# A change to a kernel

A Trainium2 kernel in raw Bass. Each change is traced through the code before it is run; then its result is given, and at the end why.

## The inputs

From the reference program:

~~~python
D_MODEL = 1024
BATCH = 1
SEQ = 512
DEPTH = 1
DEC_BATCH = 1
DEC_SEQ = 32
PAST_LEN = 256
CHUNK = 64
SSM_EXPAND = 2
D_INNER = SSM_EXPAND * D_MODEL
SSM_HEAD_DIM = 64
SSM_HEADS = D_INNER // SSM_HEAD_DIM
SSM_GROUPS = 8
SSM_HPG = SSM_HEADS // SSM_GROUPS
D_STATE = 128
SSM_CONV = 4
CONV_DIM = D_INNER + 2 * SSM_GROUPS * D_STATE
HEAD_DIM = 64
N_HEADS = D_MODEL // HEAD_DIM
N_KV_HEADS = 4
Q_PER_KV = N_HEADS // N_KV_HEADS
WINDOW = 128
PREV_CHUNKS = WINDOW // CHUNK
ROT_DIM = HEAD_DIM // 4
ROPE_THETA = 500000.0
D_FF = ((8 * D_MODEL // 3 + 255) // 256) * 256
FFN_CONV = 3
NORM_EPS = 1e-6
_IN_WIDTHS = (D_INNER, CONV_DIM, SSM_HEADS, N_HEADS * HEAD_DIM, N_KV_HEADS * HEAD_DIM, N_KV_HEADS * HEAD_DIM, 2 * D_MODEL)
IN_SPLITS = tuple(sum(_IN_WIDTHS[:i + 1]) for i in range(len(_IN_WIDTHS) - 1))
IN_WIDTH = sum(_IN_WIDTHS)
kernel_name = 'hybrid_ssd_swa_sink_convffn_stream_step'
~~~

The reference program's inputs, by name, type and shape:

~~~text
x_prompt: float32 [1, 512, 1024]
x_sample: float32 [1, 32, 1024]
cache_k: float32 [1, 1, 128, 4, 64]
cache_v: float32 [1, 1, 128, 4, 64]
state_ssm: float32 [1, 1, 32, 64, 128]
state_conv: float32 [1, 1, 3, 4096]
state_ffn_conv: float32 [1, 1, 2, 2816]
c_prompt: float32 [1, 1024]
c_sample: float32 [1, 1024]
w_ada: float32 [1, 1024, 6144]
b_ada: float32 [1, 6144]
norm_mix_pre: float32 [1, 1024]
norm_mix_post: float32 [1, 1024]
w_in: float32 [1, 1024, 9760]
ssm_conv_w: float32 [1, 4, 4096]
ssm_conv_b: float32 [1, 4096]
ssm_dt_bias: float32 [1, 32]
ssm_a_log: float32 [1, 32]
ssm_d: float32 [1, 32]
ssm_norm: float32 [1, 2048]
attn_sinks: float32 [1, 16]
w_ssm_out: float32 [1, 2048, 1024]
w_att_out: float32 [1, 1024, 1024]
w_out: float32 [1, 1024, 1024]
norm_ffn_pre: float32 [1, 1024]
norm_ffn_post: float32 [1, 1024]
w_ffn_in: float32 [1, 1024, 5632]
ffn_conv_w: float32 [1, 3, 2816]
ffn_conv_b: float32 [1, 2816]
w_ffn_out: float32 [1, 2816, 1024]
~~~

## The kernel

This version passes the check below. Parts that the changes do not touch are left out, as marked.

~~~python
from contextlib import ExitStack
import concourse.bass as bass
import numpy as np
from concourse import mybir
F32 = mybir.dt.float32
F32R = mybir.dt.float32r
ALU = mybir.AluOpType
ACT = mybir.ActivationFunctionType
AX = mybir.AxisListType
P = 128
D = 1024
KB = D // P
T, S = 512, 32
# ... lines 14 to 18 left out
GROUPS, HPG, HD, NS = 8, 4, 64, 128
GT = 6
KV, CH, WIN = 4, 64, 128
KEYS = WIN + CH
FT = 22
# ... lines 24 to 27 left out
SCAN = [(128 * c, 128) for c in range(T // 128)] + [(S0, S)]
RAW_SLOTS, HL_SLOTS = 3, 2
# ... lines 30 to 35 stand in the diff
RANGES = [(0, T, 0), (S0, S, 1)]
def halves(ap):
# ... lines 38 to 40 left out
def bcast_mid(ap, n):
    return ap.unsqueeze(2).to_broadcast((ap.shape[0], ap.shape[1], n))
def build_layer(nc, i, o, scratch):
    top = ExitStack()
    def sb(stack, name, shape, dt=F32, side=None):
        return stack.enter_context(nc.sbuf_tensor(name, shape, dt, side=side))
    def sems(stack, names):
        return [stack.enter_context(nc.semaphore(n)) for n in names.split()]
    with top:
        psum = top.enter_context(nc.psum_tensor("psum", [P, 8, 512], F32))
        ident = sb(top, "ident", [P, P])
        ones = sb(top, "ones", [P, P])
        consts = sb(top, "consts", [P, 2])
        eps_c, one_c = consts[:, 0:1], consts[:, 1:2]
        vecs = sb(top, "vecs", [P, 4, KB])
# ... lines 56 to 63 stand in the diff
        w_lo = [sb(top, f"w_lo{n}", [P, KB, P], F32R) for n in range(HL_SLOTS)]
        hp_hi = sb(top, "hp_hi", [P, KB, TW], F32R)
        hp_lo = sb(top, "hp_lo", [P, KB, TW], F32R)
        def slot(s):
            return psum[:, 2 * s:2 * s + 2, 0:HW]
        class Stream:
            def __init__(self, stack, tag, sources, base, ready, following):
                self.own, self.src, self.base = len(sources), sources + following, base
                self.raw_ready, self.hl_ready = (RAW_SLOTS, HL_AHEAD) if ready else (0, 0)
                self.landed = sems(stack, " ".join(f"{tag}_landed{n}" for n in range(RAW_SLOTS)))
                self.hi_done, self.lo_done, self.used = sems(stack, f"{tag}_hi {tag}_lo {tag}_used")
# ... lines 75 to 94 left out
            def split_hi(self, act, n):
# ... lines 96 to 99 left out
                if n in self.wait_free:
                    sem, count = self.wait_free[n]
# ... lines 102 to 139 left out
        def chain(sem):
            count = [0]
            def link(eng, ins):
                count[0] += 1
# ... lines 144 to 164 stand in the diff
        QK = NK + NQ
        DT, V0, G0 = QK, QK + 1, QK + 3
        NCH = G0 + GT
        w = Stream(top, "b", [i["w_qkv"][n] for n in range(G0)] + [group_chunk(n) for n in range(GT)],
# ... lines 169 to 178 stand in the diff
            c_th = sb(st, "c_th", [P, KB, 2])
# ... lines 180 to 190 left out
            (in_x0, in_x1, in_cc, in_c, c_s, ada_done, row_s, turn_s, sq_s, root_s, dve_s, h_s, hi_s, sq_used, const_s,
# ... lines 192 to 198 stand in the diff
                @block.sync
                def _(sp):
                    sp.dma_start(c_in[:], i["c"]).then_inc(in_cc, 16)
                    for n in range(2):
                        rows = slice(CHUNK * n, CHUNK * (n + 1))
                        sp.dma_start(x[:, rows, :], i["x"][:, rows, :]).then_inc(in_x[n], 16)
                    sp.dma_start(ident[:], i["ident"]).then_inc(in_c, 16)
                    sp.dma_start(consts[:], i["consts"]).then_inc(in_c, 16)
                    sp.dma_start(vecs[:], i["vecs"]).then_inc(in_c, 16)
# ... lines 208 to 231 stand in the diff
                        if t % CHUNK == 0:
                            act.wait_ge(in_x[t // CHUNK], 16)
# ... lines 234 to 236 left out
                    w.split_hi(act, 0)
# ... lines 238 to 246 stand in the diff
                        act.wait_ge(xr_s, t + 1)
                        if t >= 2:
                            act.wait_ge(lo_s, t - 1)
                        for (a, b, s) in ((0, T, 0), (S0, TW, 1)):
                            ins = act.activation(h[t % 2][:, a:b], xr[t % 2][:, a:b], ACT.Identity, bias=mod[:, t, s:s + 1],
# ... lines 252 to 254 left out
                        act.activation(hp_hi[:, t, :], h[t % 2][:], ACT.Copy).then_inc(hi_s, 1)
# ... lines 256 to 272 stand in the diff
                        dve.wait_ge(add_s, t)
                    w.split_lo(dve, 0)
                    dve.wait_ge(root_s, 1)
                    link(dve, dve.reciprocal(rstd[:], rstd[:]))
# ... lines 277 to 280 left out
                    scaled(0)
# ... lines 282 to 290 stand in the diff
                        if c == 0:
                            w.split_lo(dve, 1)
                        for t in range(first, first + CHUNK):
# ... lines 294 to 304 left out
                def _(pe):
# ... lines 306 to 350 stand in the diff
            w.block = FIRST * KB
            del w_hi[HL_SLOTS:], w_lo[HL_SLOTS:]
        with ExitStack() as loop_st:
# ... lines 354 to 386 left out
            class Values:
                def evac_turned(self, act, kv):
                    n, m, bank, u = self.n, 2 * self.n, self.bank + kv % 2, KV * self.turn_no + kv
# ... lines 390 to 395 left out
                def turn(self, pe, kv):
                    n, m, bank = self.n, 2 * self.n, self.bank + kv % 2
                    pe.wait_ge(self.pn_s, 2 * KV * self.turn_no + 2 * kv + 2)
                    if kv >= 2:
                        pe.wait_ge(self.pe_s, KV * self.turn_no + kv - 1)
                    for par in range(2):
                        pe.transpose(psum[:, bank, par * P:par * P + m], sc[0:m, 2 * kv + par, 0:WIN], ident[0:m, 0:m])
                        mm = pe.transpose(psum[0:n, bank, 256 + par * P:256 + par * P + m], sc[0:m, 2 * kv + par, WIN:WIN + n],
                                          ident[0:m, 0:m])
                    mm.then_inc(self.pt_s, 1)
# ... lines 406 to 428 left out
            class SampleAttention(Values):
# ... lines 430 to 435 left out
                def scores(self, pe, kv):
# ... lines 437 to 441 left out
                    for par in range(2):
                        rows = slice(64 * par, 64 * par + 64)
# ... lines 444 to 477 left out
            class PromptAttention(Values):
# ... lines 479 to 511 left out
                def exps(self, act, pair):
# ... lines 513 to 516 left out
                    for kv in range(2):
                        for par in range(2):
                            u = 4 * pair + 2 * kv + par
                            act.activation(sc[:, u, k0:KEYS], psum[:, 6 + par, KEYS * kv + k0:KEYS * kv + KEYS], ACT.Exp,
                                           bias=nmx[:, u:u + 1], scale=HD ** -0.5, accum_out=sm[:, u:u + 1])
# ... lines 522 to 533 left out
            with ExitStack() as st:
# ... lines 535 to 537 left out
                zeros = sb(st, "zeros", [P, 256])
# ... lines 539 to 541 left out
                v_sb = sb(st, "v_sb", [P, 5, 256])
# ... lines 543 to 553 left out
                ada_g1 = [sb(st, f"ada_g{n}", [P, KB, ADA_W]) for n in range(2)]
# ... lines 555 to 565 left out
                vt_s, v_s, row_done, row_s, turn_s, bias_s = sems(st, "b_vt b_v b_rowdone b_row b_turn b_bias")
# ... lines 567 to 569 left out
                with nc.Block(no_gpsimd_drain=True) as block:
                    @block.sync
                    def _(sp):
# ... lines 573 to 592 left out
                        def load_block(p, n, j):
                            ks = slice(KB // 2 * j, KB // 2 * (j + 1))
                            sp.dma_start(ada_g1[n][:, ks, :], i["w_ada"][(SHIFT2, GATE1)[p] + n, :, ks, :]).then_inc(ada_in[p], 16)
                        for n in range(RAW_SLOTS + EARLY, NCH):
# ... lines 597 to 605 left out
                            if j < QK:
                                sp.wait_ge(rope_s, j + 1)
                                r = qk_rot[j % 2]
                                if j < NK:
                                    for a in range(2):
                                        rows, kv = slice(64 * a, 64 * a + 64), 2 * j + a
# ... lines 612 to 623 left out
                        sp.dma_start(o["v_s"][WIN - S:WIN, :], v_sb[0:S, 4, :]).then_inc(copy_s, 16)
# ... lines 625 to 637 left out
                        sp.dma_start(scratch["att"][:, :, S0:TW], oc[:, :, 0:S]).then_inc(sample_out, 16)
                    @block.gpsimd
                    def _(pool):
                        pool.memset(zeros[:], 0.0).then_inc(init_s, 1)
# ... lines 642 to 646 left out
                            w.split_lo(pool, n)
# ... lines 648 to 657 stand in the diff
                            if n == AT + 3:
                                at.evac_out(act)
                            act.wait_ge(w.used, n + 1)
                            if n < QK:
                                if n >= 2:
                                    act.wait_ge(rope_s, n - 1)
                                act.activation(halves(qk[n % 2][:]), prod(n), ACT.Copy).then_inc(evac_s, 1)
                            elif n == DT:
                                act.wait_ge(in_s, 80)
                                act.activation(halves(dt_v[:]), psum[0:32, 2 * (n % 2):2 * (n % 2) + 2, 0:HW], ACT.Identity,
                                               bias=dt_par[:, 0:1]).then_inc(evac_s, 1)
# ... lines 669 to 671 left out
                                act.wait_ge(e_s, 2)
# ... lines 673 to 679 stand in the diff
                                if n == G0:
                                    act.wait_ge(acs_s, 1)
                                    for ci, (c0, L) in enumerate(SCAN):
                                        act.activation(edt[:, c0:c0 + L], acs[:, c0:c0 + L], ACT.Exp, scale=-1.0,
                                                       bias=acs[:, c0 + L - 1:c0 + L]).then_inc(sc_s, 1)
# ... lines 685 to 691 stand in the diff
                                    at.evac_turned(act, 1)
# ... lines 693 to 696 left out
                    def _(dve):
                        link = chain(dve_s)
                        dve.wait_ge(in_s, 80)
                        link(dve, dve.tensor_scalar(gp_all[:, :, 0:GP_CTX], gp_all[:, :, 0:GP_CTX], 0.5, None, ALU.mult))
                        for n in range(QK):
# ... lines 702 to 710 left out
                            dve.tensor_tensor(qk_rot[n % 2][:], qk_rot[n % 2][:], t_cos[n % 2][:], ALU.add).then_inc(rope_s, 1)
# ... lines 712 to 716 left out
                        link(dve, dve.scalar_tensor_tensor(out=dt[:], in0=dt_v[:], scalar=0.0, in1=dt_l[:], op0=ALU.max, op1=ALU.add))
                        link(dve, dve.tensor_scalar(da[:], dt[:], a_exp[:], -1.0, ALU.mult, ALU.mult))
                        for c0, L in SCAN:
                            ins = dve.tensor_tensor_scan(acs[:, c0:c0 + L], ones[0:32, 0:L], da[:, c0:c0 + L], 0.0,
                                                         ALU.mult, ALU.add)
                        ins.then_inc(acs_s, 1)
# ... lines 723 to 729 stand in the diff
                        for ci, (c0, L) in enumerate(SCAN):
                            ins = dve.tensor_copy(tok_all[0:L, :, ci, :, :],
# ... lines 732 to 738 stand in the diff
                        at.maxima(dve)
                        at.normalise(dve)
                    @block.tensor
                    def _(pe):
                        for n in range(NCH):
                            if n >= 2:
                                pe.wait_ge(evac_s, n - 1)
                            for k in range(KB):
                                if n >= EARLY:
                                    w.multiply(pe, slot(n % 2), hp_hi[:, k, :], hp_lo[:, k, :], k == 0, k == KB - 1)
                                if V0 < n <= G0 and k == 3:
# ... lines 750 to 758 stand in the diff
                                    pe.wait_ge(rope_s, QK - 1)
# ... lines 760 to 773 stand in the diff
                                    pe.wait_ge(bias_s, 1)
# ... lines 775 to 778 left out
                                if u in (0, 1, 3, 5):
                                    at.turn(pe, (u + 1) // 2)
                                elif u == 7:
                                    at.values(pe)
# ... lines 783 to 798 stand in the diff
            with ExitStack() as st:
# ... lines 800 to 816 left out
                (conv_s, tap_s, th_s, silu_s, eb_s, cdec_s, tr_s, xd_s, bt_s, w_s, xt_s, dif_s, dece_s, y_s, ds_s,
                 ye_s, hst_s, evac_s, yout_s, gout_s, acsb_s, dve_s, h0_s, cbe_s, cout_s, ctx_s, last_in) = sems(st, names)
# ... lines 819 to 976 left out
                def scan_output(dve, g, c):
# ... lines 978 to 981 left out
                    for t in range(2):
                        ins = dve.scalar_tensor_tensor(out=y[:, t, c0:c0 + L], in0=cv[:, 2 + t, c0:c0 + L],
# ... lines 984 to 986 left out
                def scan_state(dve, g, c):
# ... lines 988 to 993 left out
                    for r in range(HPG):
                        ins = dve.scalar_tensor_tensor(out=h_[:, r, :], in0=h_[:, r, :], scalar=e_b[:, r, c0 + L - 1:c0 + L],
# ... lines 996 to 1002 left out
                def dve_group(dve, g, link):
                    at.turn_no = g
                    def taps(t, ks):
                        if ks[0] == 1:
                            dve.wait_ge(tap_s, 4 * g + t + 1)
                        for k in ks:
                            ins = dve.scalar_tensor_tensor(
# ... lines 1010 to 1286 left out
        with ExitStack() as st:
# ... lines 1288 to 1597 left out
            mod_row = sb(st, "mod_row_o", [P, 2, ADA_W])
            with ExitStack() as ms:
                w_hi += [sb(ms, f"wt_hi{n}", [P, KB, P], F32R) for n in range(4)]
                w_lo += [sb(ms, f"wt_lo{n}", [P, KB, P], F32R) for n in range(4)]
                ada = [sb(ms, f"ada_o{n}", [P, KB // 2, ADA_W]) for n in range(4)]
# ... lines 1603 to 1618 left out
                (add_s, ev_s, sqo_s, oss_s, sqx_s, ssx_s, root_s, x_s, h_s, hhi_s, dve_s, hlo_s) = sems(
                    ms, "o_add o_ev o_sqo o_oss o_sqx o_ssx o_root o_x o_h o_hhi o_dve o_hlo")
# ... lines 1621 to 1627 stand in the diff
                        def load_ada(p):
                            if p >= 4:
                                sp.wait_ge(row_done, p // 2 - 1)
                            sp.dma_start(ada[p % 4][:], i["w_ada"][SCALE2 + p // 2][:, KB // 2 * (p % 2):KB // 2 * (p % 2 + 1), :]).then_inc(
                                in_ada[p % 4], 16)
# ... lines 1633 to 1683 left out
                    def _(act):
                        def out_tile(h, m):
                            e = OUT.index((h, m))
                            bank = 2 * (m % 2) + h
# ... lines 1688 to 1693 left out
                            act.activation(sqo[e % 2], psum[:, bank, 0:HW], ACT.Square).then_inc(sqo_s, 1)
                            act.activation(half_of(mrg[:, m, :], h), psum[:, bank, 0:HW], ACT.Copy).then_inc(ev_s, 1)
                        def root_of(bank, h):
                            act.activation(half_of(rs, h), psum[:, bank, 0:HW], ACT.Sqrt, bias=eps_c, scale=1.0 / D).then_inc(root_s, 1)
# ... lines 1698 to 1703 left out
                        def square(c):
                            h, t = divmod(c, KB)
                            act.wait_ge(x_s, c + 1)
# ... lines 1707 to 1717 stand in the diff
                            act.activation(half_of(hq_hi[:, t, :], h), tmp[c % 3][:, 0:HW], ACT.Copy).then_inc(hhi_s, 1)
# ... lines 1719 to 1723 left out
                        out_tile(1, 1)
# ... lines 1725 to 1731 stand in the diff
                        w.split_hi(act, F0 + 2)
                        square(1)
# ... lines 1734 to 1740 stand in the diff
                        square(5)
# ... lines 1742 to 1756 left out
                        out_root(1)
# ... lines 1758 to 1768 stand in the diff
                    def _(dve):
                        link = chain(dve_s)
                        def add_out(h, m):
# ... lines 1772 to 1776 left out
                            dve.tensor_tensor(total, sqo[(e - 1) % 2] if m == 1 else total, sqo[e % 2], ALU.add).then_inc(add_s, 1)
                        def reciprocal(count, bank, h):
                            dve.wait_ge(root_s, count)
                            link(dve, dve.reciprocal(psum[:, bank, 0:HW], half_of(rs, h)))
                        def residual(c):
# ... lines 1782 to 1785 left out
                            for c0, L, g in HALF_RANGES[h]:
                                ins = dve.scalar_tensor_tensor(out=mrg[:, t, c0:c0 + L], in0=mrg[:, t, c0:c0 + L],
# ... lines 1788 to 1811 left out
                        for t in range(5, 8):
# ... lines 1813 to 1819 stand in the diff
                        modulated(0)
# ... lines 1821 to 1837 left out
                    def _(pe):
# ... lines 1839 to 1847 left out
                        def row_steps(p):
# ... lines 1849 to 1857 stand in the diff
                            for k in range(KB):
# ... lines 1859 to 1865 left out
                        for m in range(2, KB):
# ... lines 1867 to 1877 left out
                            if m == 3:
                                x_squares(0)
# ... lines 1880 to 1889 stand in the diff
                            f, up = divmod(n, 2)
                            return 2 * (2 * up + f % 2)
                        for n in range(4):
# ... lines 1893 to 1905 left out
                            elif n == 2:
                                for c in range(10, 16):
# ... lines 1908 to 1914 stand in the diff
                                w.half(pe, psum[:, ffn_bank(n) + 1, 0:HW], F0 + n, k, hq_hi, hq_lo, 1, w.used)
# ... lines 1916 to 1918 left out
            tile_s, = sems(st, "z_tile")
            wide_hi = sb(st, "wide_hi", [P, FT - KB, TW], F32R)
            wide_lo = sb(st, "wide_lo", [P, FT - KB, TW], F32R)
            with ExitStack() as ms:
# ... lines 1923 to 1926 left out
                (in_s, fe_s, fcv_s, fth_s, fsl_s, ff_s, fhi_s, flo_s, fst_s, dve_s, z_s, o_s) = sems(
# ... lines 1928 to 1936 left out
                with nc.Block(no_gpsimd_drain=True) as block:
# ... lines 1938 to 1980 left out
                    def _(dve):
                        link = chain(dve_s)
# ... lines 1983 to 2024 left out
            with ExitStack() as ms:
# ... lines 2026 to 2033 left out
                LAST = KB - 1
                with nc.Block(no_gpsimd_drain=True) as block:
# ... lines 2036 to 2057 left out
                    def _(act):
                        n = 3
                        for m in range(LAST):
# ... lines 2061 to 2067 left out
                            act.activation(halves(fo[:, m, :]), slot(m % 2), ACT.Copy).then_inc(ev_s, 1)
# ... lines 2069 to 2073 left out
                        for p, (c0, L, bank, sbank) in enumerate(PARTS):
                            act.wait_ge(part_s, p + 1)
                            act.activation(sq[1][:, c0:c0 + L], psum[:, bank, 0:L], ACT.Square).then_inc(sq7_s, 1)
# ... lines 2077 to 2082 left out
                            act.activation(rs0[:, c0:c0 + L], psum[:, sbank, 0:L], ACT.Sqrt, bias=eps_c, scale=1.0 / D).then_inc(root_s, 1)
                    @block.vector
                    def _(dve):
                        link = chain(dve_s)
                        def gated(t):
                            for c0, L, g in RANGES:
# ... lines 2089 to 2095 stand in the diff
                            dve.tensor_tensor(sq_sum[:], sq[0][:] if t == 1 else sq_sum[:], sq[t % 2][:], ALU.add).then_inc(add_s, 1)
                            dve.wait_ge(add_s, t)
# ... lines 2098 to 2100 left out
                        for p, (c0, L, _, sbank) in enumerate(PARTS):
# ... lines 2102 to 2105 left out
                            for t in range(KB):
# ... lines 2107 to 2109 left out
                                else:
                                    link(dve, dve.tensor_tensor(f, f, psum[:, sbank, 0:L], ALU.mult))
                                    dve.tensor_tensor(y, y, f, ALU.add).then_inc(y_s, 1)
                    @block.tensor
                    def _(pe):
                        for m in range(1, LAST):
                            if m >= 2:
                                pe.wait_ge(ev_s, m - 1)
                            for k in range(FT):
# ... lines 2119 to 2127 stand in the diff
                            return pe.matmul(psum[:, sbank, 0:L], ones[:], src[:, c0:c0 + L], start=first, stop=not first)
                        for p, (c0, L, bank, _) in enumerate(PARTS):
                            for k in range(FT):
                                n, kk = divmod(LAST * FT + k, KB)
                                if p == 0 and kk == 0:
# ... lines 2133 to 2154 left out
def kernel(**inputs):
# ... lines 2156 to 2165 left out
    at = np.cumsum([0, inner, conv_dim, n_heads, 1024, 256, 256, 2048])
# ... lines 2167 to 2178 left out
    ada = a["w_ada"][0].reshape(KB, P, 6 * D // ADA_W, ADA_W).transpose(2, 1, 0, 3)
# ... lines 2180 to 2194 left out
    inv = (f32(theta) ** (-np.arange(half, dtype=f32) / f32(half))).astype(f32)
    ang = (pos[None, :] * inv[:, None]).astype(f32)
    cos, sin = np.ones((P, TW), f32), np.zeros((P, TW), f32)
    for b in (0, 64):
        for j in range(half):
            cos[b + j] = cos[b + half + j] = np.cos(ang[j])
            sin[b + j], sin[b + half + j] = -np.sin(ang[j]), np.sin(ang[j])
    sk = a["attn_sinks"][0].reshape(KV, 2, 2)
# ... lines 2203 to 2211 stand in the diff
        x=x, c=c, pick_rows=pick_rows, ident=np.eye(P, dtype=f32), consts=consts, mask_u=np.triu(np.ones((P, P), f32)),
        vecs=np.stack([columns(a[n][0]) for n in ("norm_mix_pre", "norm_mix_post", "norm_ffn_pre", "norm_ffn_post")], 1),
        b_ada=columns(a["b_ada"][0]), w_ada=ada, w_qkv=np.concatenate([chunks(w_k), chunks(w_q), chunks(w_dt), chunks(w_v)]),
        w_grp=w_grp, w_gate=gc, w_att=w_att, w_ssm=chunks(a["w_ssm_out"][0]), w_out=chunks(a["w_out"][0]),
        w_ffn_in=w_ffn_in, w_ffn_out=w_ffn_out, gp=gp, fpar=fpar, cos=cos, sin=sin,
        dt_par=np.stack([a["ssm_dt_bias"][0], a["ssm_a_log"][0]], 1), sinks=sinks, sinks_s=sinks_s, state=state,
# ... lines 2218 to 2232 left out
    def rows(cols):
        return got["y"][:, :, cols].transpose(2, 1, 0).reshape(1, -1, D)
# ... lines 2235 to 2248 left out
~~~

## The check

Each version is built for the chip and then run in the instruction-level simulator with its race detector on. The run must end, and the outputs must be finite and agree with the reference within bounds. A version can fail by a data race, a semaphore race, a deadlock, NaN or inf, wrong values, a read of memory that it has not written, or a refusal by the build. The simulator fills memory that was never written with NaN and refuses most reads of bytes that still belong to an earlier tile.

## Change 1, to the kernel above

~~~diff
--- before.py
+++ after.py
@@ -30,6 +30,8 @@
 Y_SLOTS = 4
 WIDE = 384
 QUADS, CW = 4, 32
+PLACES = 4
+C_AT = 2 * (PLACES - 1)
 HL_AHEAD = 1
 ADA_W = 512
 (SHIFT1, SCALE1, GATE1, SHIFT2, SCALE2, GATE2) = range(0, 6 * D // ADA_W, D // ADA_W)
@@ -56,8 +58,8 @@
         mod = sb(top, "mod", [P, 48, 2])
         gain = sb(top, "gain", [P, 2, KB, 2])
         gate = sb(top, "gate", [P, 2, KB, 2])
-        c_silu = sb(top, "c_silu", [P, KB, CW])
-        pick_rows = sb(top, "pick_rows", [P, 2])
+        c_silu = sb(top, "c_silu", [P, KB, C_AT + CW])
+        pick_rows = sb(top, "pick_rows", [P, 2 * PLACES])
         b_ada = sb(top, "b_ada", [P, 48])
         raw_w = [sb(top, f"raw_w{n}", [P, D]) for n in range(RAW_SLOTS)]
         w_hi = [sb(top, f"w_hi{n}", [P, KB, P], F32R) for n in range(HL_SLOTS)]
@@ -144,21 +146,26 @@
                 ins.then_inc(sem, 1)
                 eng.wait_ge(sem, count[0])
             return link
-        def modulation_step(pe, bank, block, k):
-            q = k % QUADS
-            return pe.matmul(psum[CW * q:CW * (q + 1), bank, :], c_silu[:, k, :], block[:, k, :], start=k < QUADS,
-                             stop=k >= KB - QUADS)
-        def turn_rows(pe, bank, col, row):
+        def modulation_step(pe, bank, rows, k, place, first, last):
+            q, at = k % QUADS, C_AT - 2 * place
+            return pe.matmul(psum[CW * q:CW * (q + 1), bank, :], c_silu[:, k, at:at + CW], rows, start=first and k < QUADS,
+                             stop=last and k >= KB - QUADS)
+        def turn_rows(pe, bank, col, row, places):
             for b in range(ADA_W // P):
-                mm = pe.matmul(psum[:, bank, col + 2 * b:col + 2 * b + 2], row[:, b * P:(b + 1) * P], pick_rows[:], start=True,
+                at = col + 2 * places * b
+                mm = pe.matmul(psum[:, bank, at:at + 2 * places], row[:, b * P:(b + 1) * P], pick_rows[:, 0:2 * places], start=True,
                                stop=True)
             return mm
-        def add_bias(dve, first, count, bank, col=0):
-            return dve.tensor_tensor(mod[:, first:first + count, :], psum[:, bank, col:col + 2 * count].rearrange("p (a b) -> p a b", b=2),
-                                     bcast_mid(b_ada[:, first:first + count], 2), ALU.add)
+        def add_bias(dve, first, rows, bank, col, places, place=0):
+            blocks = ADA_W // P
+            found = psum[:, bank, col:col + 2 * places * blocks].rearrange("p (b j s) -> p j b s", b=blocks, j=places)
+            out, bias = mod[:, first:first + blocks * rows, :], b_ada[:, first:first + blocks * rows]
+            return dve.tensor_tensor(out.rearrange("p (j b) s -> p j b s", j=rows), found[:, place:place + rows],
+                                     bias.rearrange("p (j b) -> p j b", j=rows).unsqueeze(3).to_broadcast((P, rows, blocks, 2)),
+                                     ALU.add)
         sample_out, = sems(top, "sample_out")
         late_st = ExitStack()
-        late_row = sb(late_st, "late_row", [P, 4, ADA_W], side="right")
+        late_row = sb(late_st, "late_row", [P, 2, ADA_W], side="right")
         def group_chunk(n):
             return i["w_grp"][bass.ds(n * P, P), :]
         NK, NQ = 2, 8
@@ -169,10 +176,11 @@
                    0, False, [group_chunk(GT + n) for n in range(RAW_SLOTS)])
         with ExitStack() as st:
             CHUNK = KB // 2
-            UP = [(SCALE1, 16), (SHIFT1, 0), (SCALE1 + 1, 24), (SHIFT1 + 1, 8)]
-            MOD_BANK = [2, 3, 7, 7]
+            ROWS = [SCALE1, SHIFT1, SCALE1 + 1, SHIFT1 + 1]
+            UP = [0, 16]
+            MOD_BANK = [2, 7]
             FIRST = 3
-            ada = [sb(st, f"ada{n}", [P, KB, ADA_W]) for n in range(len(UP))]
+            ada = [sb(st, f"ada{n}", [P, KB, ADA_W]) for n in range(len(ROWS))]
             mod_row = late_row
             x = sb(st, "x", [P, KB, TW])
             c_in = sb(st, "c_in", [P, KB, 2])
@@ -192,7 +200,7 @@
              lo_s, add_s, pad_s, recip_s, xr_s, gain_s) = sems(
                 st, "a_x0 a_x1 a_cc a_c a_silu a_ada_done a_row a_turn a_sq a_root a_dve a_h a_hi a_squsd a_const a_lo a_add a_pad"
                     " a_recip a_xr a_gain")
-            in_ada = sems(st, " ".join(f"a_ada{n}" for n in range(2 * len(UP))))
+            in_ada = sems(st, " ".join(f"a_ada{n}" for n in range(2 * len(ROWS))))
             in_x = [in_x0, in_x1]
             first_sem = in_x0.num
             with nc.Block(no_gpsimd_drain=True) as block:
@@ -208,24 +216,25 @@
                     sp.dma_start(pick_rows[:], i["pick_rows"]).then_inc(in_c, 16)
                     sp.dma_start(b_ada[:], i["b_ada"]).then_inc(in_c, 16)
                     w.load(sp, 0)
-                    for n in range(2 * len(UP)):
+                    for n in range(2 * len(ROWS)):
                         if n in (2, 5):
                             w.load(sp, 1 if n == 2 else 2)
                         a, ks = n // 2, slice(KB // 2 * (n % 2), KB // 2 * (n % 2 + 1))
-                        sp.dma_start(ada[a][:, ks, :], i["w_ada"][UP[a][0], :, ks, :]).then_inc(in_ada[n], 16)
+                        sp.dma_start(ada[a][:, ks, :], i["w_ada"][ROWS[a], :, ks, :]).then_inc(in_ada[n], 16)
                     for n in range(RAW_SLOTS, RAW_SLOTS + FIRST):
                         w.load(sp, n)
                 @block.gpsimd
                 def _(pool):
-                    pool.memset(c_silu[:, :, 2:CW], 0.0).then_inc(pad_s, 1)
+                    pool.memset(c_silu[:, :, 0:C_AT], 0.0).then_inc(pad_s, 1)
+                    pool.memset(c_silu[:, :, C_AT + 2:], 0.0).then_inc(pad_s, 1)
                     pool.memset(ones[:], 1.0).then_inc(const_s, 1)
                     pool.memset(h[0][:, T:S0], 0.0).then_inc(const_s, 1)
                     pool.memset(h[1][:, T:S0], 0.0).then_inc(const_s, 1)
                 @block.scalar
                 def _(act):
-                    def take_row(a):
-                        act.wait_ge(ada_done, a + 1)
-                        act.activation(mod_row[:, a, :], psum[:, MOD_BANK[a], :], ACT.Copy).then_inc(row_s, 1)
+                    def take_rows(c):
+                        act.wait_ge(ada_done, c + 1)
+                        act.activation(mod_row[:, c, :], psum[:, MOD_BANK[c], :], ACT.Copy).then_inc(row_s, 1)
                     act.wait_ge(in_cc, 16)
                     act.activation(c_th[:], c_in[:], ACT.Tanh, scale=0.5).then_inc(c_s, 1)
                     for t in range(KB):
@@ -238,9 +247,8 @@
                     act.wait_ge(in_c, 80)
                     act.wait_ge(sq_used, 1)
                     act.activation(halves(rstd[:]), slot(0), ACT.Sqrt, bias=eps_c, scale=1.0 / D).then_inc(root_s, 1)
-                    take_row(0)
                     w.split_hi(act, 1)
-                    take_row(1)
+                    take_rows(0)
                     act.wait_ge(const_s, 3)
                     for t in range(KB):
                         act.wait_ge(gain_s, t // CHUNK + 1)
@@ -256,17 +264,16 @@
                         if t == 1:
                             w.split_hi(act, 2)
                         if t == CHUNK - 1:
-                            take_row(2)
-                            take_row(3)
+                            take_rows(1)
                         if t in (CHUNK + 1, CHUNK + 3):
                             w.split_hi(act, FIRST + (t - CHUNK - 1) // 2)
                 @block.vector
                 def _(dve):
                     link = chain(dve_s)
                     dve.wait_ge(c_s, 1)
-                    link(dve, dve.scalar_tensor_tensor(out=c_silu[:, :, 0:2], in0=c_th[:], scalar=1.0, in1=c_in[:],
+                    link(dve, dve.scalar_tensor_tensor(out=c_silu[:, :, C_AT:C_AT + 2], in0=c_th[:], scalar=1.0, in1=c_in[:],
                                                        op0=ALU.add, op1=ALU.mult))
-                    dve.tensor_scalar(c_silu[:, :, 0:2], c_silu[:, :, 0:2], 0.5, None, ALU.mult).then_inc(c_s, 1)
+                    dve.tensor_scalar(c_silu[:, :, C_AT:C_AT + 2], c_silu[:, :, C_AT:C_AT + 2], 0.5, None, ALU.mult).then_inc(c_s, 1)
                     for t in range(1, KB):
                         dve.wait_ge(sq_s, t + 1)
                         dve.tensor_tensor(rstd[:], sq[0][:] if t == 1 else rstd[:], sq[t % 2][:], ALU.add).then_inc(add_s, 1)
@@ -282,9 +289,9 @@
                     scaled(1)
                     for c in range(2):
                         first = CHUNK * c
-                        dve.wait_ge(turn_s, 2 * c + 2)
-                        link(dve, add_bias(dve, first, CHUNK, 6, UP[2 * c + 1][1]))
-                        link(dve, add_bias(dve, KB + first, CHUNK, 6, UP[2 * c][1]))
+                        dve.wait_ge(turn_s, c + 1)
+                        link(dve, add_bias(dve, first, 1, 6, UP[c], 2, 1))
+                        link(dve, add_bias(dve, KB + first, 1, 6, UP[c], 2, 0))
                         dve.scalar_tensor_tensor(out=gain[:, 0, first:first + CHUNK], in0=mod[:, KB + first:KB + first + CHUNK, :],
                                                  scalar=1.0, in1=bcast_mid(vecs[:, 0, first:first + CHUNK], 2), op0=ALU.add,
                                                  op1=ALU.mult).then_inc(gain_s, 1)
@@ -306,45 +313,42 @@
                     def half_block(a, j):
                         pe.wait_ge(in_ada[2 * a + j], 16)
                         for k in range(KB // 2 * j, KB // 2 * (j + 1)):
-                            mm = modulation_step(pe, MOD_BANK[a], ada[a], k)
+                            mm = modulation_step(pe, MOD_BANK[a // 2], ada[a][:, k, :], k, a % 2, a % 2 == 0, a % 2 == 1)
                         return mm
                     def rows(k, tiles):
                         pe.wait_ge(lo_s, k + 1)
                         for n in tiles:
                             for hh in range(2):
                                 w.half(pe, psum[:, 2 * n + hh, 0:HW], n, k, hp_hi, hp_lo, hh, w.used if hh == 1 else None)
-                    def turn(a):
-                        pe.wait_ge(row_s, a + 1)
-                        turn_rows(pe, 6, UP[a][1], mod_row[:, a, :]).then_inc(turn_s, 1)
+                    def turn(c):
+                        pe.wait_ge(row_s, c + 1)
+                        turn_rows(pe, 6, UP[c], mod_row[:, c, :], 2).then_inc(turn_s, 1)
                     pe.wait_ge(c_s, 2)
-                    pe.wait_ge(pad_s, 1)
+                    pe.wait_ge(pad_s, 2)
                     half_block(0, 0)
-                    half_block(0, 1).then_inc(ada_done, 1)
+                    half_block(0, 1)
                     pe.wait_ge(const_s, 1)
                     pe.wait_ge(add_s, KB - 1)
                     for hh in range(2):
                         mm = pe.matmul(psum[:, hh, 0:HW], ones[:], rstd[:, hh * HW:(hh + 1) * HW], start=True, stop=True)
                     mm.then_inc(sq_used, 1)
                     half_block(1, 0)
+                    half_block(1, 1).then_inc(ada_done, 1)
                     pe.wait_ge(in_c, 80)
                     turn(0)
-                    half_block(1, 1).then_inc(ada_done, 1)
-                    turn(1)
                     pe.wait_ge(root_s, 1)
                     rows(0, range(2))
                     rows(1, range(2))
                     half_block(2, 0)
-                    half_block(2, 1).then_inc(ada_done, 1)
+                    half_block(2, 1)
                     rows(2, range(2))
                     for k in range(3):
                         rows(k, (2,))
-                    pe.wait_ge(row_s, 3)
                     half_block(3, 0)
                     half_block(3, 1).then_inc(ada_done, 1)
                     pe.wait_ge(gain_s, 1)
                     rows(3, range(1))
-                    turn(2)
-                    turn(3)
+                    turn(1)
                     rows(3, range(1, FIRST))
                     for k in range(CHUNK, KB):
                         rows(k, range(FIRST))
@@ -648,10 +652,6 @@
                         w.all_split(pool)
                     @block.scalar
                     def _(act):
-                        def take_rows(p):
-                            for j in range(2):
-                                act.wait_ge(row_done, 2 * p + j + 1)
-                                act.activation(late_row[:, 2 - 2 * p + j, :], psum[:, 6 - 2 * p + j, :], ACT.Copy).then_inc(row_s, 1)
                         for n in range(NCH):
                             if n >= EARLY:
                                 w.split_hi(act, n + 2)
@@ -673,7 +673,6 @@
                                 act.activation(dt_l[:], dt_e[:], ACT.Ln, bias=one_c[0:32]).then_inc(e_s, 1)
                             elif n < G0:
                                 if n == V0:
-                                    take_rows(0)
                                     act.wait_ge(rope_s, QK)
                                 act.activation(halves(qk[n % 2][:]), slot(n % 2), ACT.Copy).then_inc(evac_s, 1)
                             else:
@@ -685,7 +684,8 @@
                                     act.wait_ge(init_s, 5)
                                 act.activation(halves(raw[:, n - G0, LEAD:]), slot(n % 2), ACT.Copy).then_inc(evac_s, 1)
                                 if n == AT - 1:
-                                    take_rows(1)
+                                    act.wait_ge(row_done, 4)
+                                    act.activation(late_row[:, 0, :], psum[:, 6, :], ACT.Copy).then_inc(row_s, 1)
                                 if n == AT + 1:
                                     at.exps(act)
                                     at.evac_turned(act, 0)
@@ -723,7 +723,7 @@
                         for j in range(2):
                             dve.wait_ge(vt_s, j + 1)
                             dve.tensor_copy(v_sb[:, 0:4, j * P:(j + 1) * P], psum[:, 4 + j, :].rearrange("p (a c) -> p a c", a=4))
-                            dve.tensor_copy(v_sb[0:S, 4, j * P:(j + 1) * P], psum[0:S, 6 + j, 0:P]).then_inc(v_s, 1)
+                            dve.tensor_copy(v_sb[0:S, 4, j * P:(j + 1) * P], psum[0:S, 7, j * P:(j + 1) * P]).then_inc(v_s, 1)
                         dve.wait_ge(sc_s, 5)
                         dve.tensor_scalar(nacs[:], acs[:], -1.0, None, ALU.mult).then_inc(sc_s, 1)
                         dve.wait_ge(tr_s, 1)
@@ -732,7 +732,7 @@
                                             psum[0:L, 7, 96 * ci:96 * ci + 96].rearrange("p (a g r) -> p g a r", a=3, g=GROUPS))
                         ins.then_inc(tok_s, 1)
                         dve.wait_ge(turn_s, 1)
-                        link(dve, add_bias(dve, 2 * KB, 2 * KB, 6))
+                        link(dve, add_bias(dve, 2 * KB, 4, 6, 0, PLACES))
                         dve.tensor_tensor(gate[:, 0], mod[:, 2 * KB:3 * KB, :], bcast_mid(vecs[:, 1, :], 2), ALU.mult).then_inc(bias_s, 1)
                         for kv in range(KV):
                             at.evac_scores(dve, kv)
@@ -750,9 +750,8 @@
                                     j = n - 1 - V0
                                     pe.wait_ge(evac_s, n)
                                     pe.wait_ge(rope_s, QK)
-                                    pe.wait_ge(row_s, 2)
                                     for a, (c0, L) in enumerate(SCAN):
-                                        out = psum[0:L, 4 + j, a * P:a * P + P] if a < 4 else psum[0:L, 6 + j, 0:P]
+                                        out = psum[0:L, 4 + j, a * P:a * P + P] if a < 4 else psum[0:L, 7, j * P:j * P + P]
                                         mm = pe.transpose(out, qk[(n - 1) % 2][:, c0:c0 + L], ident[:])
                                     mm.then_inc(vt_s, 1)
                                 if n == DT + 1 and k == 2:
@@ -760,14 +759,13 @@
                                     pe.wait_ge(ada_in[0], 64)
                                     for j in range(2):
                                         for kk in range(KB):
-                                            mm = modulation_step(pe, 6 + j, ada_g1[j], kk)
+                                            mm = modulation_step(pe, 6, ada_g1[j][:, kk, :], kk, 2 + j, j == 0, False)
                                         mm.then_inc(row_done, 1)
                                 if n == AT - 1 and k == 4:
-                                    pe.wait_ge(v_s, 2)
                                     pe.wait_ge(ada_in[1], 64)
                                     for j in range(2):
                                         for kk in range(KB):
-                                            mm = modulation_step(pe, 4 + j, ada_g1[j], kk)
+                                            mm = modulation_step(pe, 6, ada_g1[j][:, kk, :], kk, j, False, j == 1)
                                         mm.then_inc(row_done, 1)
                                 if n == AT + 1 and k == 1:
                                     pe.wait_ge(tok_s, 1)
@@ -783,16 +781,14 @@
                             if n == AT:
                                 pe.wait_ge(sc_s, 6)
                                 pe.wait_ge(rope_s, QK)
+                                pe.wait_ge(v_s, 2)
                                 for ci, (c0, L) in enumerate(SCAN):
                                     for a, src in enumerate((dt, edt, nacs)):
                                         mm = pe.transpose(psum[0:L, 7, 96 * ci + 32 * a:96 * ci + 32 * a + 32],
                                                           src[:, c0:c0 + L], ident[0:32, 0:32])
                                 mm.then_inc(tr_s, 1)
-                                for j in (2, 3, 0, 1):
-                                    if j < 2:
-                                        pe.wait_ge(row_s, 2 + j + 1)
-                                    mm = turn_rows(pe, 6, 8 * j, late_row[:, j, :])
-                                mm.then_inc(turn_s, 1)
+                                pe.wait_ge(row_s, 1)
+                                turn_rows(pe, 6, 0, late_row[:, 0, :], PLACES).then_inc(turn_s, 1)
             late_st.close()
             mrg_st = ExitStack()
             mrg = sb(mrg_st, "mrg", [P, KB, TW], side="right")
@@ -1621,7 +1617,7 @@
                 x_in = sems(ms, " ".join(f"o_xin{n}" for n in range(4)))
                 in_ada = sems(ms, " ".join(f"o_ada{n}" for n in range(4)))
                 row_done, row_s, turn_s = sems(ms, "o_rowdone o_row o_turn")
-                ROW_BANK = (5, 7, 1, 3)
+                ROW_BANK = (5, 1)
                 with nc.Block(no_gpsimd_drain=True) as block:
                     @block.sync
                     def _(sp):
@@ -1707,11 +1703,9 @@
                             if c >= 4:
                                 act.wait_ge(ssx_s, c - 3)
                             act.activation(sqx[c % 4], half_of(mrg[:, t, :], h), ACT.Square).then_inc(sqx_s, 1)
-                        def row(a):
-                            act.wait_ge(row_done, a + 1)
-                            if a >= 2:
-                                act.wait_ge(turn_s, 1)
-                            act.activation(mod_row[:, a % 2, :], psum[:, ROW_BANK[a], :], ACT.Copy).then_inc(row_s, 1)
+                        def rows(c):
+                            act.wait_ge(row_done, 2 * c + 2)
+                            act.activation(mod_row[:, c, :], psum[:, ROW_BANK[c], :], ACT.Copy).then_inc(row_s, 1)
                         def h_hi(c):
                             h, t = divmod(c, KB)
                             act.wait_ge(h_s, c + 1)
@@ -1725,7 +1719,6 @@
                         for m in range(2, KB):
                             w.split_hi(act, O0 + m + 2)
                             out_tile(0, m)
-                        row(0)
                         out_root(0)
                         out_tile(1, 2)
                         square(0)
@@ -1734,7 +1727,7 @@
                         out_tile(1, 3)
                         square(2)
                         square(3)
-                        row(1)
+                        rows(0)
                         w.split_hi(act, F0 + 3)
                         square(4)
                         out_tile(1, 4)
@@ -1758,11 +1751,10 @@
                         w.split_hi(act, F0 + 5)
                         for c in range(8, 12):
                             square(c)
-                        row(2)
                         for c in range(12, 16):
                             square(c)
                         x_root(1)
-                        row(3)
+                        rows(1)
                         for c in range(8, 16):
                             h_hi(c)
                     @block.vector
@@ -1813,7 +1805,7 @@
                             residual(t)
                         add_out(1, 4)
                         dve.wait_ge(turn_s, 1)
-                        link(dve, add_bias(dve, 4 * KB, KB, 0))
+                        link(dve, add_bias(dve, 4 * KB, 2, 0, 0, 2))
                         link(dve, dve.scalar_tensor_tensor(out=gain[:, 1], in0=mod[:, 4 * KB:5 * KB, :], scalar=1.0,
                                                            in1=bcast_mid(vecs[:, 2, :], 2), op0=ALU.add, op1=ALU.mult))
                         reciprocal(2, X_BANK[0], 0)
@@ -1849,9 +1841,7 @@
                             a = p // 2
                             pe.wait_ge(in_ada[p % 4], 16 * (p // 4 + 1))
                             for k in range(KB // 2 * (p % 2), KB // 2 * (p % 2 + 1)):
-                                q = k % QUADS
-                                mm = pe.matmul(psum[CW * q:CW * (q + 1), ROW_BANK[a], :], c_silu[:, k, :], ada[p % 4][:, k % 4, :],
-                                               start=k < QUADS, stop=k >= KB - QUADS)
+                                mm = modulation_step(pe, ROW_BANK[a // 2], ada[p % 4][:, k % 4, :], k, a % 2, a % 2 == 0, a % 2 == 1)
                             if p % 2:
                                 mm.then_inc(row_done, 1)
                         for m in range(2):
@@ -1880,10 +1870,8 @@
                                 x_squares(1)
                             elif m == 4:
                                 pe.wait_ge(ev_s, evicted(0, KB - 1))
-                                for a in range(2):
-                                    pe.wait_ge(row_s, a + 1)
-                                    mm = turn_rows(pe, 0, 8 * a, mod_row[:, a, :])
-                                mm.then_inc(turn_s, 1)
+                                pe.wait_ge(row_s, 1)
+                                turn_rows(pe, 0, 0, mod_row[:, 0, :], 2).then_inc(turn_s, 1)
                                 for c in range(3, 7):
                                     x_squares(c)
                         def ffn_bank(n):
@@ -1908,7 +1896,7 @@
                                     x_squares(c)
                                 row_steps(6)
                                 row_steps(7)
-                        pe.wait_ge(row_s, 4)
+                        pe.wait_ge(row_s, 2)
                         for k in range(KB):
                             pe.wait_ge(hlo_s, KB + k + 1)
                             for n in range(3):
@@ -2089,7 +2077,7 @@
                                 ins = dve.tensor_scalar(fo[:, t, c0:c0 + L], fo[:, t, c0:c0 + L], gate[:, 1, t, g:g + 1], None, ALU.mult)
                             ins.then_inc(gated_s, 1)
                         dve.wait_ge(turn_s, 1)
-                        link(dve, add_bias(dve, 5 * KB, KB, 6))
+                        link(dve, add_bias(dve, 5 * KB, 2, 6, 0, 2))
                         link(dve, dve.tensor_tensor(gate[:, 1], mod[:, 5 * KB:6 * KB, :], bcast_mid(vecs[:, 3, :], 2), ALU.mult))
                         for t in range(1, LAST):
                             dve.wait_ge(sq_s, t + 1)
@@ -2119,9 +2107,7 @@
                                 w.multiply(pe, slot(m % 2), wide(k, 0), wide(k, 1), k == 0, k == FT - 1,
                                            tile_s if k == FT - 1 else None)
                             if m == 1:
-                                for a in range(2):
-                                    mm = turn_rows(pe, 6, 8 * a, mod_row[:, a, :])
-                                mm.then_inc(turn_s, 1)
+                                turn_rows(pe, 6, 0, mod_row[:, 1, :], 2).then_inc(turn_s, 1)
                         pe.wait_ge(ev_s, LAST - 1)
                         def add_up(p, src, first):
                             c0, L, _, sbank = PARTS[p]
@@ -2203,9 +2189,10 @@
     sinks = np.repeat(sk.transpose(1, 0, 2).reshape(2, 2 * KV), CH, axis=0)
     sinks_s = np.concatenate([np.repeat(sk.transpose(1, 0, 2).reshape(2, 2 * KV), S, axis=0)] * 2, axis=0)
     state = a["state_ssm"][0, 0].reshape(GROUPS, HPG * HD, NS).transpose(0, 2, 1).reshape(GROUPS * P, HPG * HD)
-    pick_rows = np.zeros((P, 2), f32)
+    pick_rows = np.zeros((P, 2 * PLACES), f32)
     for q in range(QUADS):
-        pick_rows[CW * q, 0] = pick_rows[CW * q + 1, 1] = 1.0
+        for j in range(2 * PLACES):
+            pick_rows[CW * q + j, j] = 1.0
     consts = np.zeros((P, 2), f32)
     consts[:, 0], consts[:, 1] = EPS, 1.0
     ins = dict(
~~~

### Trace

1. The diff, hunk by hunk.
- Constants: `PLACES = 4`, `C_AT = 6`.
- Tiles: `c_silu` becomes [128, 8, 38] and `pick_rows` [128, 8].
- Helpers: `modulation_step`, `turn_rows` and `add_bias` gain places. `late_row` shrinks from four rows to two.
- First block: `ROWS`, `UP = [0, 16]`, `MOD_BANK = [2, 7]`; two pad memsets; one `take_rows` per pair; new counts on `pad_s`, `ada_done`, `row_s`, `turn_s`.
- Second block, ACT: `take_rows` goes; one copy of bank 6 after `row_done` 4.
- Second block, DVE: V tail read from bank 7 at `j * P`; one `add_bias` of four rows.
- Second block, PE: V tail transposes go to bank 7; all gate rows go to bank 6; `row_s` 2 and the early `v_s` 2 go; `v_s` 2 appears at `AT`.
- Out block: `ROW_BANK = (5, 1)`; row counts halve.
- Last block: one `turn_rows`.
- Host: `pick_rows` filled for eight columns.

2. Does the shifted window put each row in its place? `at = C_AT - 2 * place` gives 6, 4, 2, 0. The silu pair sits at columns 6 and 7, so it appears at stationary columns 2·place and 2·place+1. The remaining 30 columns are zero and add zero to the other places. Memsets cover 0:6 and 8:38, DVE writes 6:8, and PE waits `c_s` 2 and `pad_s` 2. All 38 columns are written before the first read.

3. Flags: `start=first and k < QUADS` starts each of the four quadrants once, at k = 0..3 of the first block. Later blocks add over the same 512 columns. The Trainium skill says a start clears the bank's bits on the written quadrants only, so quadrant 1 starting does not disturb quadrant 0.

4. Indices of the turn: the host sets `pick_rows[32q + j, j]`, so the four quadrants are summed for each j. With places = 2 each b takes four columns, 16 in all; `UP` 0 and 16 do not overlap. `add_bias` reads b·2·places + 2·j + s. For c = 0 place 1 is SHIFT1 into mod 0:4 and place 0 is SCALE1 into mod 8:12. For c = 1 the targets are 4:8 and 12:16. These agree with `ROWS`. The operands have at most three free dims, one tensor from PSUM, on VectorE, which suits the three 3-D patterns the Trainium skill gives for this instruction.

5. First block, bank 2: `rows(0, range(2))` writes banks 0..3. Can it overwrite bank 2 before ACT copies it? `turn(0)` waits `row_s` 1 ahead of it on PE, and that increment is on the ACT copy. Closed.

6. First block, bank 7: blocks 2 and 3 accumulate there with only banks 0..5 written between. `ada_done` 2 comes from `half_block(3, 1)`, and ACT reaches `take_rows(1)` at t = 3. PE needs `lo_s` 3 before it, which needs ACT trips 0..2 only, so no cycle. `turn(1)` writes bank 6 after `gain_s` 1, which follows both c = 0 reads of bank 6 on DVE.

7. Second block, bank 6: QK = 10, DT = 10, V0 = 11, G0 = 13. At n = 11, k = 2, places 2 and 3 take SHIFT2 with j = 0 starting. At `AT - 1`, places 0 and 1 take GATE1 without start. The V tail no longer touches bank 6, so the bits survive the printed lines between. ACT waits `row_done` 4 and copies; PE waits `row_s` 1 before turning over bank 6. The mod target 16:32 is GATE1, then SHIFT2, matching places 0..3.

8. Second block, V tail: before, j = 0 used bank 6 and j = 1 bank 7. Now both use `psum[0:L, 7, j * P:j * P + P]`. The condition `V0 < n <= G0 and k == 3` gives n = 12 with j = 0 and n = 13 with j = 1. DVE after `vt_s` 1 reads `psum[0:S, 7, 0:128]`. PE at n = 13 writes `psum[0:S, 7, 128:256]`. Both lie in partitions 0..31 of bank 7. Does anything hold PE until that read ends?

9. Waits of PE at n = 13: `evac_s` 12 at the top, then `evac_s` 13 and `rope_s` 10 at k = 3, plus the weight splits. `evac_s` 13 comes from ACT's copy of n = 12. That ACT trip waits `w.used` 13, with `rope_s` 10 a trip earlier; neither follows the V copy. ACT's `acs_s` wait is at n = 13, later, and DVE increments `acs_s` before the V copies anyway. The splits come from ACT and GpSimd. The read's own increment is `v_s` 1, after `dve.tensor_copy(v_sb[0:S, 4, ...])`. The only printed PE wait on `v_s` is `pe.wait_ge(v_s, 2)` at n == `AT`, after the j = 1 transposes. SP's middle lines are left out, but nothing printed makes weight 13 wait for `v_s`.

10. Does disjointness of columns save it? The Trainium skill states that TensorE writing and VectorE reading one bank and quadrant at once raise PSUM_COLLISION even at disjoint columns. DVE may still be in the j = 0 copy of bank 4, or behind on the dt chain, when PE begins j = 1. The pair is unordered. The deleted `row_s` 2 wait, on ACT, would not have ordered it either.

11. Remaining reuse of bank 7: the dt transposes at `AT` come after `v_s` 2, so both tails have been read. Moving `v_s` 2 past `AT - 1` is covered there, because that modulation now writes bank 6 and not banks 4 and 5.

12. Out block: blocks 0, 1 go to bank 5 and blocks 2, 3 to bank 1. `rows(c)` waits `row_done` 2 and 4; `mod_row` slots 0 and 1 are separate, so the dropped `turn_s` wait is not needed. The second ffn halves of bank 1 follow `row_s` 2. The full use of bank 5 between blocks is in left-out lines. The last block turns `mod_row[:, 1]`, which holds GATE2, into mod 40:48.

13. The arithmetic and the counts agree. The one fault found is bank 7: the PE write of the j = 1 V tail against the DVE read of the j = 0 tail, with no wait between. It is missing in the dependency structure on every schedule, so a race report over that bank is the expected first failure.

Verdict before the run: it fails with a data race (chance of passing: 14 in 100).

### Result

The version failed with a data race.

~~~text
PsumBankConflict: PSUM bank conflict (core 0): PE WRITE(psum) and the earlier DVE READ(psum) both use PSUM bank 7, partitions 0-31, and nothing orders them: the earlier instruction is DVE instruction #88 and engine PE is only synchronized with DVE instructions through #79.
Prior Instruction I-913 : DVE TensorCopy out=[dt.float32@v_sb_set+1024:[[1280, 32], [1, 128]]] in=[dt.float32@psum_set+3584:[[4096, 32], [1, 128]]]  update:S[b_v]++1
Current Instruction I-1517 :  PE Matmult out=[dt.float32@psum_set+3712:[[4096, 32], [1, 128]]] in=[dt.float32@ident_set:[[128, 128], [1, 128]], dt.float32@qk0_set+516:[[548, 128], [1, 32]]] start_tensor_calc=True stop_tensor_calc=True is_transpose=True tile_size=(128, 32) tile_position=(0, 0)  update:S[b_vt]++1
~~~

## Trying a fix

Steps 8 to 10 found this fault. PE I-1517 writes `psum_set+3712`, bank 7 at column 128, while DVE I-913 reads `+3584`, column 0, on the same 32 partitions. I-913 raises `b_v` to 1; the j = 1 tail transpose must wait for that count.

~~~diff
--- before.py
+++ after.py
@@ -752,4 +752,6 @@
                                     pe.wait_ge(rope_s, QK)
                                     for a, (c0, L) in enumerate(SCAN):
+                                        if a == 4 and j == 1:
+                                            pe.wait_ge(v_s, 1)
                                         out = psum[0:L, 4 + j, a * P:a * P + P] if a < 4 else psum[0:L, 7, j * P:j * P + P]
                                         mm = pe.transpose(out, qk[(n - 1) % 2][:, c0:c0 + L], ident[:])
~~~

`v_s` 1 follows the j = 0 tail read, so the only later write of bank 7 near it is ordered. No cycle shows: that read needs `vt_s` 1, and the DVE work ahead needs ACT trips that end before PE reaches n = 13. The four j = 1 transposes into bank 5 need no wait. The remaining risk is a hidden fault in the out block, where bank 5 now holds its rows longer among left-out lines. Chance of passing: 84 in 100.

The patched version passed the check.

The run confirms that the `v_s` wait closes the reported pair and that no further fault stops the check; the patched version was not run on a chip. The patch cures the fault. It gives up the overlap of the j = 1 tail transpose, and of the PE work queued behind it, with the DVE copy of the j = 0 tail. The forecast's claim of no cycle rests partly on left-out DVE and ACT lines.

## Why change 1 failed

The deciding rule stands in the Trainium skill's PSUM page: a TensorE write and a VectorE read may not meet in one bank and quadrant, even at disjoint columns. In the kernel before the change, `psum[0:L, 6 + j, 0:P]` gave each V tail its own bank, so these lines needed no wait between the two tails. A chip would raise `PSUM_COLLISION` and could return wrong data whenever the two accesses overlap.

The trace in hindsight. Steps 8 to 10 decided it, and they hold: the shared bank 7, the list of PE waits at n = 13, and the rule on disjoint columns.

Step 9 left SP's unprinted lines open; "only synchronized with DVE instructions through #79" settles that they order PE behind no later DVE instruction. The patched version passes with only the `v_s` 1 wait added, so in the simulator the place arithmetic, the bank 6 accumulation and the counts of steps 2 to 7 bring no failure. Step 12's use of bank 5 rested on left-out lines; the same pass settles that in the simulator.

To carry over. When a change packs two buffers into disjoint columns of one PSUM bank and quadrant, check that the PE write of the second and the other engine's read of the first are ordered, because the conflict goes by bank and quadrant and not by columns.
